# A change to a kernel

A Trainium2 kernel in Tile. Each change is traced through the code before it is run; then its result is given, and at the end why.

## The inputs

From the reference program:

~~~python
D_MODEL = 1024
BATCH = 1
SEQ = 512
DEPTH = 2
DEEPNORM_ALPHA = (2.0 * DEPTH) ** 0.25
DEEPNORM_BETA = (8.0 * DEPTH) ** -0.25
LN_EPS = 1e-5
N_ATTN_HEADS = 8
REL_BUCKETS = 32
REL_MAX_DIST = 2048
A_HEADS = 8
A_HEAD_DIM = D_MODEL // 16
A_WIDTH = A_HEADS * A_HEAD_DIM
A_PATTERNS = ((128, 1), (512, 4), (2048, 16))
A_BLOCK = 128
B_HEADS = 4
B_HEAD_DIM = D_MODEL // 8
B_WIDTH = B_HEADS * B_HEAD_DIM
B_CHUNK = 128
B_CONV = 4
AB_AQ = 0
AB_AK = AB_AQ + A_WIDTH
AB_AV = AB_AK + A_WIDTH
AB_BQ = AB_AV + A_WIDTH
AB_BK = AB_BQ + B_WIDTH
AB_BV = AB_BK + B_WIDTH
AB_BO = AB_BV + B_WIDTH
AB_BI = AB_BO + B_WIDTH
AB_BF = AB_BI + B_HEADS
AB_PROJ = AB_BF + B_HEADS
AB_MIX = A_WIDTH + B_WIDTH
C_HEADS = 8
C_GROUPS = 2
C_HPG = C_HEADS // C_GROUPS
C_HEAD_DIM = D_MODEL // 8
C_WIDTH = C_HEADS * C_HEAD_DIM
CMP_BLOCK = 32
CMP_STRIDE = 16
CMP_HIDDEN = 256
SLC_BLOCK = 64
SLC_TOP_N = 16
WIN = 512
C_QBLOCK = 64
C_OFF_KV = C_WIDTH
C_PROJ = C_OFF_GATE + 3 * C_HEADS
~~~

The reference program's inputs, by name, type and shape:

~~~text
x: float32 [1, 512, 1024]
rel_bias: float32 [32, 8]
ln_g: float32 [2, 2, 1024]
ln_b: float32 [2, 2, 1024]
ab_w_in: float32 [1, 1024, 3592]
ab_gate_b: float32 [1, 8]
ab_conv: float32 [1, 4, 1024]
ab_head_norm: float32 [1, 512]
ab_w_out: float32 [1, 1024, 1024]
c_w_in: float32 [1, 1024, 2584]
c_gate_b: float32 [1, 24]
c_cmp_pos: float32 [1, 2, 32, 128]
c_cmp_w1: float32 [1, 2, 4096, 256]
c_cmp_w2: float32 [1, 2, 256, 128]
c_w_out: float32 [1, 1024, 1024]
moe_wr_g: float32 [2, 1024, 4]
moe_br_g: float32 [2, 4]
moe_wr_e: float32 [2, 4, 1024, 4]
moe_br_e: float32 [2, 4, 4]
moe_w_gate: float32 [2, 16, 1024, 512]
moe_w_up: float32 [2, 16, 1024, 512]
moe_w_down: float32 [2, 16, 512, 1024]
~~~

## The kernel

This version passes the check below. Parts that the changes do not touch are left out, as marked.

~~~python
import math
from contextlib import ExitStack
import concourse.bass as bass
import concourse.tile as tile
from concourse import mybir
from concourse._compat import with_exitstack
F32 = mybir.dt.float32
F32R = mybir.dt.float32r
BF16 = mybir.dt.bfloat16
I32 = mybir.dt.int32
AF = mybir.ActivationFunctionType
OP = mybir.AluOpType
# ... lines 13 to 16 left out
S, D, P = 512, 1024, 128
NB = S // P
KT = D // P
E, H = 16, 512
# ... lines 21 to 30 left out
RING, RA, SPLITS = 9, 4, 4
def view(ap, offset, dims):
    return bass.AP(tensor=ap.tensor, offset=ap.offset + offset, ap=dims)
# ... lines 34 to 37 left out
class Stream:
    def __init__(self, k):
        self.k = k
        self.chunks = []
        self.raw = {}
# ... lines 43 to 48 left out
    def load(self, n, pool, queue=None, tag="raw", room=False):
        if n >= len(self.chunks) or n in self.raw:
            return
        queue = queue or self.k.nc.sync
        if tag == "raw":
            t = pool.tile([P, 4096], F32, name="raw")
            self.raw[n] = [t[:, q * 1024:(q + 1) * 1024] for q in range(4)]
            loads = [queue.dma_start(t[:, i * 2048:(i + 1) * 2048], self.chunks[n][:, i * 2048:(i + 1) * 2048])
                     for i in range(2)]
        else:
            self.raw[n] = [pool.tile([P, 1024], F32, name=tag) for _ in range(4)]
            loads = [queue.dma_start(t, self.chunks[n][:, q * 1024:(q + 1) * 1024])
                     for q, t in enumerate(self.raw[n])]
        for x in loads:
# ... lines 63 to 65 left out
            self.loads.append(x.ins)
    def high(self, n, q, engine=None):
        k = self.k
        h = k.split.tile([P, 1024], F32R, name="sh")
        r = self.raw[n][q]
# ... lines 71 to 75 left out
    def low(self, n, q, engine=None):
# ... lines 77 to 79 left out
        r = self.raw[n][q]
# ... lines 81 to 93 left out
def rsqrt(k, v, n, tag):
    nc = k.nc
    y = k.small.tile([P, n], F32, name=tag + "y", bufs=2)
# ... lines 97 to 101 left out
def ln_stats(k, x, st=None):
    nc = k.nc
    if st is None:
        st = k.small.tile([P, 2, 6], F32, name="lnst", bufs=2)
        for w in range(2):
            nc.vector.bn_stats(st[:, w], x[w])
    mv = k.small.tile([P, 2], F32, name="lnmv", bufs=2)
    nc.vector.bn_aggr(mv, st.rearrange("p a b -> p (a b)"))
    r = k.small.tile([P, 1], F32, name="lnr", bufs=2)
    nc.scalar.activation(r, mv[:, 1:2], AF.Sqrt, bias=k.eps)
    return mv, r
def ln_alone(k, x, t, gb, mv, r):
    nc = k.nc
    for w in range(2):
        c = slice(w * 512, w * 512 + 512)
        nc.vector.scalar_tensor_tensor(t[:, c], x[w], mv[:, 0:1], gb[:, 0, c], op0=OP.subtract, op1=OP.mult)
        if w == 0:
            nc.vector.reciprocal(r, r)
        nc.vector.scalar_tensor_tensor(t[:, c], t[:, c], r, gb[:, 1, c], op0=OP.mult, op1=OP.add)
def ln_scale(k, x, t, mv, r, shared=False):
# ... lines 122 to 125 left out
    b = k.small.tile([P, 1], F32, name="lnb", bufs=2)
# ... lines 127 to 129 left out
def ln_affine(k, t, gb, shared=False):
    nc = k.nc
    c = [slice(w * 512, w * 512 + 512) for w in range(2)]
    for w in range(2):
        nc.vector.tensor_tensor(t[:, c[w]], t[:, c[w]], gb[:, 0, c[w]], op=OP.mult)
    for w in range(2):
        eng = nc.vector if shared and w else nc.gpsimd
        eng.tensor_tensor(t[:, c[w]], t[:, c[w]], gb[:, 1, c[w]], op=OP.add)
# ... lines 138 to 140 left out
        self.before = {}
# ... lines 142 to 160 left out
def bank(k, name):
    return k.ps.tile([P, 512], F32, name=name, bufs={"acc": 2, "s": 2, "pt": 2, "x": 1, "o": 1}[name])
# ... lines 163 to 165 left out
def weights_blocks(k, n, xh, xl, evac):
    nc, st = k.nc, k.stream
    ps = {}
    def step(eb, part):
        q = part
        if part == 0:
            ps[eb] = bank(k, "acc")
# ... lines 173 to 182 left out
def tokens_blocks(k, n, xh, xl, evac):
    nc, st = k.nc, k.stream
    def step(tb):
        ps = bank(k, "acc")
# ... lines 187 to 202 left out
def out_blocks(k, n, yh, yl, evac, ahead=True, pairs=(), parted=False):
    nc, st = k.nc, k.stream
    banks = {}
    def step(tb, w, part=None):
        if not part:
            banks[tb, w] = bank(k, "acc")
        ps = banks[tb, w]
# ... lines 210 to 219 left out
    def pair(tb):
        ps = [bank(k, "acc") for _ in range(2)]
# ... lines 222 to 237 left out
def out_first(k, n, yh, yl, xsrc, tt):
# ... lines 239 to 242 left out
        nc.vector.scalar_tensor_tensor(t, t, ALPHA, ps, op0=OP.mult, op1=OP.add)
    def residual(j):
        tt.append(k.s["de"[j]].tile([P, 2, D], F32, name="s"))
        nc.gpsimd.dma_start(tt[j], view(xsrc, j * 256 * D, [[D, P], [P * D, 2], [1, D]]))
    return residual, out_blocks(k, n, yh, yl, evac, parted=True)
def out_second(k, n, yh, yl, tt, which, moe):
    nc = k.nc
    gb = k.s["a"].tile([P, 2, D], F32, name="s")
    nc.gpsimd.dma_start(gb, view(k.gb, which * 2 * D, [[0, P], [D, 2], [1, D]]))
    rows = [tt[tb // 2][:, tb % 2] for tb in range(NB)]
    st = {}
    def evac(tb, w, c, ps):
        nc.vector.tensor_tensor(rows[tb][:, c], rows[tb][:, c], ps, op=OP.add)
        if w == 0:
            st[tb] = k.small.tile([P, 2, 6], F32, name="lnst", bufs=2)
# ... lines 258 to 260 left out
    with k.order:
        for tb in range(NB + 1):
# ... lines 263 to 280 left out
            if tb:
                ln_affine(k, rows[tb - 1], gb, end)
# ... lines 283 to 285 left out
def small_proj(k, w, m, xh, xl):
# ... lines 287 to 291 left out
    ps = bank(k, "acc")
# ... lines 293 to 295 left out
def softmax(k, Pt, i, sp, bias, mul=None):
# ... lines 297 to 299 left out
    st = k.small.tile([P, 2], F32, name="smx", bufs=8)
# ... lines 301 to 308 left out
def turned(k, Pt, kb, halves=False):
    nc = k.nc
    n = 512 - P * kb
    pp = bank(k, "pt")
    for i in range(kb, NB):
        nc.tensor.transpose(pp[:, P * (i - kb):P * (i - kb) + P], Pt[:, POFF[i] + P * kb:POFF[i] + P * kb + P], k.ident)
    if halves and kb < NB - 1:
        pt = [k.w2.tile([P, 512], F32R, name="w2k") for _ in range(2)]
        nc.scalar.copy(pt[0][:, :n], pp[:, :n])
        nc.vector.tensor_tensor(pt[1][:, :n], pp[:, :n], pt[0][:, :n].bitcast(F32), op=OP.subtract)
        return pt
    pt = k.w2.tile([P, 512], F32, name="w2k")
    nc.scalar.copy(pt[:, :n], pp[:, :n])
    return pt
# ... lines 323 to 348 left out
def raw_halves(k):
    t = k.rawA.tile([P, 2, 4, S], F32R, name="raw")
    return t[:, 0], t[:, 1]
def bias_tables(k, a):
    nc = k.nc
    t = k.s["d"].tile([32, 4, NY], F32, name="s")
    rb = k.small.tile([32, 8], F32, name="rb")
    nc.gpsimd.dma_start(t[:, 0], a["oneh"])
    nc.gpsimd.dma_start(rb, a["rel_bias"])
    nc.gpsimd.dma_start(t[0:8, 1:3], view(a["radd"], 0, [[0, 8], [NY, 2], [1, NY]]))
# ... lines 359 to 364 left out
    for h in range(8):
        nc.gpsimd.dma_start(k.rows[h].rearrange("w p y -> p w y"), view(k.row, h * 2 * NY, [[0, P], [NY, 2], [1, NY]]))
def bias_tile(k, which, h):
    t = k.bt.tile([P, 512], F32, name="bt")
    k.nc.gpsimd.dma_start(t, view(k.rows[h], which * P * NY + P - 1, [[NY - 1, P], [1, 512]]))
    return t
def transposed(k, t, hi, lo=None, groups=(0, 1)):
    nc = k.nc
    n = t.shape[0]
    for g in groups:
        pp = k.ps.tile([P, 4, P], F32, name="pt", bufs=2)
# ... lines 376 to 380 left out
def mixer_ab(k, a, moe, prefetch):
    nc, st = k.nc, k.stream
    small = k.small
    ch = k.ch_ab
    def slot(n, shape=(P, 4, S), dtype=F32):
        return k.s[n].tile(list(shape), dtype, name="s")
    for n in ch[0:2]:
        t = k.rawA.tile([P, 4096], F32, name="raw")
        st.raw[n] = [t[:, q * 1024:(q + 1) * 1024] for q in range(4)]
    for q in range(4):
        for n in ch[0:2]:
            nc.sync.dma_start(st.raw[n][q], st.chunks[n][:, q * 1024:q * 1024 + 1024])
    st.load(ch[2], k.rawA)
    def loadnext(i):
        if i < len(ch):
            st.load(ch[i], k.rawA)
    cw = small.tile([P, 8, 4], F32, name="convw")
# ... lines 398 to 402 left out
    gbias = small.tile([36, 1], F32, name="gbias")
    nc.gpsimd.dma_start(gbias[0:4], view(a["ab_gate_b"], 0, [[1, 4], [1, 1]]))
    nc.gpsimd.dma_start(gbias[32:36], view(a["ab_gate_b"], 4, [[1, 4], [1, 1]]))
# ... lines 406 to 426 left out
    four = [bank(k, n) for n in ("acc", "acc", "s", "s")]
    with InOrder(k):
        for q in range(4):
            x = st.raw[ch[0]][q].rearrange("p (a b) -> p a b", a=2)
# ... lines 431 to 475 left out
    pc = k.ps.tile([P, 2, NB, 4], F32, name="pt", bufs=2)
    for tb in range(NB):
        nc.tensor.transpose(pc[:, 0, tb], li[:, tb * P:(tb + 1) * P], k.ident[:4, :4])
        nc.tensor.transpose(pc[:, 1, tb], t[:, tb * P:(tb + 1) * P], k.ident[:4, :4])
    cols = small.tile([P, 2, NB, 4], F32, name="gcols")
# ... lines 481 to 483 left out
    nc.gpsimd.dma_start(hgb, view(a["ab_head_norm"], 0, [[0, P], [1, 512]]))
# ... lines 485 to 492 left out
    def mlstm_head(h):
# ... lines 494 to 496 left out
        for sb in range(NB):
# ... lines 498 to 508 left out
            W.append(w)
        for tb in range(NB):
# ... lines 511 to 516 left out
    def mlstm_end():
        r = small.tile([P, 4, NB], F32, name="mr")
        mv = small.tile([P, 4, NB, 2], F32, name="mmv")
        bs = small.tile([P, 4, NB, 6], F32, name="mbs")
        v = small.tile([P, 4, NB], F32, name="mvv")
# ... lines 522 to 533 left out
        for tb in range(NB):
# ... lines 535 to 539 left out
    def mlstm_out(tb):
        pp = k.ps.tile([P, 4, P], F32, name="pt", bufs=2)
# ... lines 542 to 558 left out
    for tb in range(NB):
# ... lines 560 to 565 left out
    class Unit:
# ... lines 567 to 577 left out
        def turn(self, kb):
            return turned(k, self.Pt, kb) if kb < NB else None
# ... lines 580 to 598 left out
    k.right.close()
    prefetch(2)
    out_second(k, ch[9], [yx[0][:, j] for j in range(4)], [yx[1][:, j] for j in range(4)], tt, 0, moe)
def mixer_c(k, a, xs, pre, vv, moe, prefetch):
    nc, st = k.nc, k.stream
    small = k.small
# ... lines 605 to 607 left out
    def slot(n, shape=(P, 4, S), dtype=F32):
        return k.s[n].tile(list(shape), dtype, name="s")
    def loadnext(i):
        if i < len(ch):
            st.load(ch[i], k.rawA)
    wg = k.p5.tile([P, KT, 24], F32, name="p5")
    nc.gpsimd.dma_start(wg, a["cg"])
    gbias = small.tile([24, 1], F32, name="gbc")
    nc.gpsimd.dma_start(gbias, view(a["c_gate_b"], 0, [[1, 24], [1, 1]]))
    pos = small.tile([P, 2, 32], F32, name="cpos")
# ... lines 618 to 620 left out
    fold = small.tile([P, 64], F32, name="fold")
# ... lines 622 to 629 left out
    pg = k.ps.tile([P, NB, 24], F32, name="pt", bufs=2)
    for tb in range(NB):
        nc.tensor.transpose(pg[:, tb], gs[:, tb * P:(tb + 1) * P], k.ident[:24, :24])
    gates = small.tile([P, NB, 24], F32, name="gates")
# ... lines 634 to 637 left out
    for kv in range(2):
# ... lines 639 to 652 left out
        ps = bank(k, "acc")
# ... lines 654 to 666 left out
        pf = k.ps.tile([P, 2, 64], F32, name="pt", bufs=2)
# ... lines 668 to 679 left out
        if kv == 0:
            for hb in range(2):
                nc.tensor.matmul(pc[:, :62], w2[:, 0, hb], u[:, hb], start=hb == 0, stop=hb == 1)
            kc = small.tile([P, 2, 31], F32, name="kcmp")
            nc.vector.tensor_copy(kc, pc[:, :62].rearrange("p (g n) -> p g n", g=2))
        else:
            vc = small.tile([31, 2, P], F32, name="vcmp")
# ... lines 687 to 705 left out
    class Unit:
        def __init__(self, h, br):
            self.h, self.br, self.g = h, br, h // 4
        def scores(self, i):
            h, br = self.h, self.br
            if i == NB - 1:
                self.Pt = k.p5.tile([P, 1280], F32, name="p5")
                if br == 0:
                    head["bt"] = bias_tile(k, 1, h)
                    head["pc"] = small.tile([P, NB, 32], F32, name="pc", bufs=1)
# ... lines 716 to 726 left out
            s2 = small.tile([P, 2], F32, name="smc", bufs=4)
# ... lines 728 to 736 left out
        def turn(self, kb):
            if kb < NB:
                return turned(k, self.Pt, kb, True)
# ... lines 740 to 782 left out
    k.right.close()
    prefetch(2)
    out_second(k, ch[10], [yx[0][:, j] for j in range(4)], [yx[1][:, j] for j in range(4)], tt, 2, moe)
class Moe:
    def __init__(self, k, a, layer):
        self.k, self.a, self.layer = k, a, layer
        nc = k.nc
        self.h = k.hmid[layer]
        self.acc = k.hacc[layer]
        self.last = 3 * E - 2 + layer
        self.wr = k.keep.tile([P, KT, 20], F32, name="wr")
        nc.gpsimd.dma_start(self.wr, a["wr"][layer])
        self.br = k.keep.tile([P, 20], F32, name="br")
        nc.gpsimd.dma_start(self.br, view(a["br"], layer * 20, [[0, P], [1, 20]]))
        self.lg = k.keep.tile([P, NB, 5, 4], F32, name="lg")
        self.pay = k.keep.tile([P, NB, 16, 6], BF16, name="rpay")
        nc.gpsimd.memset(self.pay[:, :, :, 2:3], 0.0)
        for tb in range(NB):
            nc.gpsimd.tensor_copy(self.pay[:, tb, :, 0:2], mid(k.tok[:, tb], 16))
    def prepare(self):
        k, nc = self.k, self.k.nc
        gbt = k.small.tile([P, 2, KT], F32, name="gbt")
        nc.gpsimd.dma_start(gbt, self.a["gbt"][2 * self.layer])
# ... lines 806 to 825 left out
    def scaled(self, tb, t):
# ... lines 827 to 829 left out
        for w in range(2):
            c, ha = slice(w * 512, w * 512 + 512), self.ha[:, (2 * tb + w) % 3]
            nc.scalar.activation(ha, t[:, c], AF.Copy, scale=ALPHA)
            nc.sync.dma_start(self.acc[tb * P:(tb + 1) * P, c], ha)
    def route(self):
        k, nc = self.k, self.k.nc
        sm = k.small
# ... lines 837 to 854 left out
        pp = k.ps.tile([P, 8, 16], F32, name="pt", bufs=2)
        for tb in range(NB):
# ... lines 857 to 859 left out
        for tb in range(NB):
# ... lines 861 to 863 left out
        flags = k.keep.tile([P, 8], I32, name="rfl")
        ox = self.ox.rearrange("p a b -> p (a b)")
        over = ox[:, 124:188].rearrange("p (a e) -> p a e", a=4)
        def later():
            for i, most in enumerate(MOST):
                nc.vector.scalar_tensor_tensor(over[:, i], pp[:, 4], float(most), k.pow2, op0=OP.is_gt, op1=OP.mult)
            nc.vector.tensor_reduce(ox[:, 0:4], over, axis=AX.X, op=OP.add)
# ... lines 871 to 878 left out
            self.flags = {i: nc.values_load(flags[0:1, i:i + 1], engines=(pe, act, dve, pool), min_val=0,
                                            max_val=2 ** E - 1) for i in (0, 3)}
            self.many = {(x, i): nc.values_load(flags[0:1, i:i + 1], engines=(x,), min_val=0, max_val=2 ** E - 1)
# ... lines 882 to 901 left out
        for tb in range(NB):
# ... lines 903 to 914 left out
    def slots(self, e, r, pp, n):
        nc = self.k.nc
        idx, wt = self.got[e]
        if n == 1:
            nc.vector.tensor_scalar(idx[:, r:r + 2], pp, self.k.offs, None, op0=OP.add)
            return
        nc.vector.tensor_reduce(wt[:, r:r + 2], pp.rearrange("p (r a b) -> p r a b", r=2, a=2), axis=AX.X, op=OP.add)
        nc.vector.tensor_scalar(idx[:, r:r + 2], wt[:, r:r + 2, 0], self.k.offs, None, op0=OP.add)
    def place(self):
        return (self.k.small.tile([P, 4], I32, name="idx", bufs=8),
                self.k.small.tile([P, 4, 2], F32, name="wsl", bufs=8))
    def fetch(self, x, idx):
        self.k.nc.gpsimd.indirect_dma_start(out=x, out_offset=None, in_=self.h.rearrange("a (b c) -> (a b) c", b=2),
                                            in_offset=bass.IndirectOffsetOnAxis(ap=idx, axis=0),
                                            bounds_check=2 * S - 1, oob_is_err=False)
    def scatter(self, y, idx):
        return self.k.nc.gpsimd.indirect_dma_start(
            out=self.acc.rearrange("a (b c) -> (a b) c", b=2),
            out_offset=bass.IndirectOffsetOnAxis(ap=idx, axis=0), in_=y, in_offset=None,
            bounds_check=2 * S - 1, oob_is_err=False, compute_op=OP.add)
    def more_than(self, engine, i, e):
        if (engine, i, e) not in self.bit:
            self.bit[engine, i, e] = self.k.nc.snap(self.many[engine, i] & (1 << e))
        return self.bit[engine, i, e] > 0
    def if_more(self, engine, i, e, many, few=None):
        with self.k.tc.If(self.more_than(engine, i, e)) as c:
            many()
        if few:
            with c.Else():
                few()
    def turn(self, x, t):
        nc = self.k.nc
        for r in range(2):
            px = bank(self.k, "pt").rearrange("p (a b) -> p a b", a=4)
            for b in range(4):
                nc.tensor.transpose(px[:, b], x[:, r, b * P:b * P + P], self.k.ident)
            if r:
                nc.vector.tensor_copy(t[:, r], px)
            else:
                nc.scalar.copy(t[:, r], px)
    def up(self, ps, t, r, w):
        for kt in range(KT):
            i, b = divmod(kt, 4)
            for c in range(2):
                self.k.nc.tensor.matmul(ps[c * 64:c * 64 + 64], t[:, r, b, i * 64:i * 64 + 64],
                                        w[c][kt // 2][:, kt % 2 * 512:kt % 2 * 512 + 512], start=kt == 0,
                                        stop=kt == KT - 1)
    def none(self, ps):
        self.k.nc.tensor.matmul(ps, self.zeros[:, 0:P], self.zeros, start=True, stop=True)
    def gated(self, s, ps, weight):
        nc = self.k.nc
        nc.scalar.activation(s, ps[:, 0:256], AF.Silu)
        nc.vector.scalar_tensor_tensor(s, s, weight, ps[:, 256:512], op0=OP.mult, op1=OP.mult)
    def turn_hidden(self, s, h):
        nc = self.k.nc
        pp = bank(self.k, "x").rearrange("p (r a b) -> p r a b", r=2, a=2)
        for r in range(2):
            for b in range(2):
                nc.tensor.transpose(pp[:, r, b], s[:, r, b * P:b * P + P], self.k.ident)
        nc.scalar.copy(h, pp)
    def down(self, py, h, r, chunk):
        for q in range(4):
            c, b = divmod(q, 2)
            for w in range(2):
                self.k.nc.tensor.matmul(py[w * 64:w * 64 + 64], h[:, r, b, c * 64:c * 64 + 64],
                                        chunk[q][:, w * 512:w * 512 + 512], start=q == 0, stop=q == 3)
    def two_rounds(self, e, w, second):
        k, nc = self.k, self.k.nc
        x = self.more
        s = x[:, 0].rearrange("p (r a) -> p r a", r=2)
        idx, wt = self.got[e]
        t = self.xt.tile([P, 2, 4, P], F32, name="xm", bufs=1)
        self.turn(x, t)
        ps = [bank(k, "s") for _ in range(2)]
        self.up(ps[0], t, 0, w)
        second(lambda: self.up(ps[1], t, 1, w), lambda: self.none(ps[1]))
        for r in range(2):
            self.gated(s[:, r], ps[r], wt[:, 2 + r, 1:2])
        h = t[:, 0].rearrange("p (r a) b -> p r a b", r=2)
        self.turn_hidden(s, h)
        py = [bank(k, "s") for _ in range(2)]
        self.down(py[0], h, 0, w[2])
        second(lambda: self.down(py[1], h, 1, w[2]), lambda: self.none(py[1]))
        for r in range(2):
            if r:
                nc.vector.tensor_copy(x[:, r], py[r])
            else:
                nc.scalar.copy(x[:, r], py[r])
        for r in range(2):
            self.scatter(x[:, r], idx[:, 2 + r:3 + r])
    def beyond(self, e):
        k, nc = self.k, self.k.nc
        w = [k.stream.raw[c] for c in k.ch_moe[self.layer][3 * e:3 * e + 3]]
        over = nc.snap(self.flags[0] & (1 << e))
        with k.tc.If(over > 0, label=f"over{self.layer}_{e}"):
            self.two_rounds(e, w, lambda many, few: self.if_more(ORDERED[0], 2, e, many, few))
    def deep(self):
        k, nc = self.k, self.k.nc
        with k.tc.If(self.flags[3] > 0, label=f"deep{self.layer}"):
            for e in range(E):
                w = []
                for c in k.ch_moe[self.layer][3 * e:3 * e + 3]:
                    t = k.moer.tile([P, 4096], F32, name="raw")
                    nc.gpsimd.dma_start(t, k.stream.chunks[c])
                    w.append([t[:, q * 1024:(q + 1) * 1024] for q in range(4)])
                for j in range(2, 4):
                    self.got[e] = self.place()
                    self.one_hot(e, self.oho, j * P)
                    pp = bank(k, "pt")[:, 0:12]
                    self.collect(e, self.oho, pp, 6)
                    self.slots(e, 2, pp, 6)
# ... lines 1026 to 1033 stand in the diff
        pool, tag = ((k.rawA, "raw") if r < RA else (k.moer, "raw") if r < RING - 2 else
                     (k.spare, "raw") if r == RING - 2 else (k.split, "sh"))
        ch = k.ch_moe[self.layer]
        k.stream.load(ch[m], pool, queue, tag, m >= RING)
    def reload(self, m):
        if m + RING < self.last:
            self.load(m + RING)
        elif m % RING >= RA and self.last + m % RING - RA < 3 * E:
            self.load(self.last + m % RING - RA)
    def run(self, following, finish):
        k, nc, st = self.k, self.k.nc, self.k.stream
        pe, act, dve, pool = ORDERED + (mybir.EngineType.Pool,)
        self.rows = [k.moe.tile([P, 2, 512], F32, name=f"rows{i}", bufs=1) for i in range(4)]
        self.more = self.rows[3]
        self.ox = k.moe.tile([P, 2, P], F32, name="hs", bufs=2)
        self.oho = k.early.tile([P, NB, 2 * P], BF16, name="oho", bufs=1)
        self.zeros = k.small.tile([P, 512], BF16, name="zeros")
        self.iota = k.small.tile([P, 2 * P], BF16, name="iota")
        self.xt = k.early
        self.got = {}
        self.oh, self.x, self.s = {}, {}, {}
        self.load(RING - 1)
        with k.order:
            nc.gpsimd.memset(self.zeros, 0.0)
            nc.vector.tensor_copy(self.iota.rearrange("p (r i s) -> p r i s", r=2, i=2),
                                  k.iota.rearrange("p (r s) -> p r s", r=2)[:, :, None].to_broadcast([P, 2, 2, 64]))
            later, weights = self.route()
            for e in range(2):
                self.got[e] = self.place()
                self.hot(e, False)
                pp = bank(k, "ox"[e])[:, 0:2]
                self.collect(e, self.oh[e], pp, 1)
                self.slots(e, 0, pp, 1)
                self.fetch_rounds(e)
            nc.gpsimd.memset(self.oho, 0.0)
            self.load(RING - 2, nc.gpsimd)
# ... lines 1070 to 1085 stand in the diff
        self.oh[e] = self.k.small.tile([P, NB, 2 * P], BF16, name="oh", bufs=2)
        self.one_hot(e, self.oh[e])
        if more:
            self.beyond_hot(e)
    def beyond_hot(self, e):
        self.if_more(ORDERED[2], 0, e, lambda: self.one_hot(e, self.oho, P))
    def find(self, e):
        pp = bank(self.k, "o")
        self.collect(e, self.oh[e], pp[:, 0:12], 6)
        self.collect(e, self.oho, pp[:, 12:24], 6)
        if e > 1:
            self.got[e] = self.place()
        self.slots(e, 0, pp[:, 0:12], 6)
        self.if_more(ORDERED[2], 0, e, lambda: self.slots(e, 2, pp[:, 12:24], 6))
    def fetch_rounds(self, e):
        x, idx = self.rows[e % 3], self.got[e][0]
        for r in range(2):
            self.fetch(x[:, r], idx[:, r:r + 1])
    def fetch_beyond(self, e):
        idx = self.got[e][0]
        def rounds():
            for r in range(2):
                self.fetch(self.more[:, r], idx[:, 2 + r:3 + r])
        self.if_more(mybir.EngineType.Pool, 0, e, rounds)
    def turned(self, e):
        self.x[e] = self.xt.tile([P, 2, 4, P], F32, name="xt", bufs=1)
        self.turn(self.rows[e % 3], self.x[e])
    def step(self, e, following):
        k, nc, st = self.k, self.k.nc, self.k.stream
        pe, act, dve, pool = ORDERED + (mybir.EngineType.Pool,)
        chunks = k.ch_moe[self.layer]
        n = e + 1
        final = e == E - 1
        def lows(*parts):
            for f in following:
# ... lines 1121 to 1145 stand in the diff
                nc.vector.tensor_tensor(t[:, 1, r], py, t[:, 0, r].bitcast(F32), op=OP.subtract)
            elif r:
                nc.vector.tensor_copy(y[r], py)
            else:
                nc.scalar.copy(y[r], py)
        if e >= 0:
# ... lines 1152 to 1166 stand in the diff
            self.if_more(pe, 1, n, lambda: self.up(ps[1], self.x[n], 1, w), lambda: self.none(ps[1]))
# ... lines 1168 to 1174 stand in the diff
            keep(1, py)
            if not final:
                k.tc.declare_no_dep(self.scatter(y[1], idx[:, 1:2]).ins, added.ins, reason="other tokens")
            if e + 4 < E:
                self.fetch_rounds(e + 4)
# ... lines 1180 to 1199 stand in the diff
                pp = bank(k, "pt")
                for tb in range(NB):
                    nc.tensor.matmul(pp[:, tb * P:tb * P + P], self.oh[E - 1][:, tb, r * P:r * P + P], ident,
                                     start=True, stop=True)
                nc.scalar.copy(self.t[:, 2048 + r * 512:2560 + r * 512], pp)
            for f in following:
                for q in range(4):
                    st.high(f, q)
    def load_back(self, *blocks, after=None):
        for tb in range(*blocks):
            x = self.k.nc.sync.dma_start(self.accs[:, tb], self.acc[tb * P:(tb + 1) * P, :])
            if after:
                self.k.tc.add_manual_dep(x.ins, after.name, mybir.DependencyInfo(
                    mybir.DependencyClass.NoSync, mybir.DependencyReason.DATA), reason="issue order")
    def tail(self, t, acc, gb, emit):
        k, nc = self.k, self.k.nc
        ps, stats, rows = {}, {}, {}
        alone = 0 if self.layer == 0 else NB - 1
        banks = (("s", "s"), ("x", "o")) + ((("s", "s"), ("x", "o")), (("acc", "acc"), ("pt", "pt")))[self.layer]
        by_pe = ((), (1, 2, 3))[self.layer]
        def back(tb):
            ps[tb] = [bank(k, n) for n in banks[tb]]
            for w in range(2):
                if tb in by_pe:
                    nc.tensor.matmul(ps[tb][w], k.ident, acc[:, tb, w * 512:w * 512 + 512], start=True, stop=False)
            for r in range(2):
                for half in range(2):
                    for w in range(2):
                        p, c = slice(w * 64, w * 64 + 64), half * 1024 + r * 512
                        o = 2048 + r * 512 + tb * P
                        nc.tensor.matmul(ps[tb][w], t[p, o:o + P], t[p, c:c + 512],
                                         start=r == half == 0 and tb not in by_pe, stop=r == half == 1)
        def add(tb):
            rows[tb] = ps[tb] if tb in by_pe else halves(acc[:, tb])
            if tb not in by_pe:
                for w in range(2):
                    nc.vector.tensor_tensor(rows[tb][w], rows[tb][w], ps[tb][w], op=OP.add)
        def scale(tb):
            if tb != alone:
                ln_scale(k, rows[tb], acc[:, tb], *stats[tb])
        def affine(tb):
            if tb == alone:
                ln_alone(k, rows[tb], acc[:, tb], gb, *stats[tb])
            else:
                ln_affine(k, acc[:, tb], gb)
        def stats_(tb):
            stats[tb] = ln_stats(k, rows[tb])
        first, rest, products, end = emit
        soon = self.layer == 0
        back(0)
        back(1)
        add(0)
        stats_(0)
        scale(0)
        back(2)
        if soon:
            affine(0)
            first(0, acc[:, 0])
        add(1)
        for tb in range(1, NB + 2):
            if tb < NB:
                stats_(tb)
            if soon and 1 < tb <= NB:
                first(tb - 1, acc[:, tb - 1])
            if tb < NB:
                scale(tb)
                if not soon and tb + 2 < NB:
                    back(tb + 2)
                if tb + 1 < NB:
                    add(tb + 1)
            if not soon and tb <= NB:
                affine(tb - 1)
                first(tb - 1, acc[:, tb - 1])
            if tb > 1:
                end(tb - 2)
            if tb <= NB:
                rest(tb - 1)
                if soon and tb < NB:
                    affine(tb)
                products(tb - 1)
# ... lines 1280 to 1282 left out
def trunk(ctx, tc, a, out, upto=4):
# ... lines 1284 to 1287 left out
    k.gb = a["gb"]
    k.stream = st = Stream(k)
    moe_aps = [[a["moe"][l, e, j] for e in range(E) for j in range(3)] for l in range(2)]
    k.ch_ab = st.add([a["xT"]] + [a["abw"][j] for j in range(7)] + [a["abo"][j] for j in range(2)])
    k.ch_moe = [st.add(moe_aps[0])]
# ... lines 1293 to 1295 left out
    k.ch_moe.append(st.add(moe_aps[1]))
    dram = ctx.enter_context(tc.tile_pool(name="dram", bufs=1, space=DRAM))
    k.hmid = [dram.tile([S, D], F32, name=f"hmid{i}") for i in range(2)]
    k.hacc = [dram.tile([S, D], F32, name=f"hacc{i}") for i in range(2)]
    k.h1 = dram.tile([S, D], F32, name="h1")
    k.row = dram.tile([8, 2, NY], F32, name="row")
    k.rows = [dram.tile([2, P, NY], F32, name=f"rows{h}") for h in range(8)]
    const = ctx.enter_context(tc.tile_pool(name="const", bufs=1))
    k.keep = ctx.enter_context(tc.tile_pool(name="keep", bufs=1))
    k.split = ctx.enter_context(tc.tile_pool(name="split", bufs=SPLITS))
    k.rawA = ctx.enter_context(tc.tile_pool(name="rawA", bufs=RA))
    k.ps = ctx.enter_context(tc.tile_pool(name="ps", bufs=1, space=PSUM))
    def pool(stack, name, bufs=1, side="left"):
        return stack.enter_context(tc.tile_pool(name=name, bufs=bufs, side=side, reuse_waits="tile"))
    def mixer_pools(tag, slots):
        left, right = ExitStack(), ExitStack()
        k.small = pool(left, "small" + tag)
        k.s = {n: pool(left, "slot" + n + tag) for n in slots}
        k.xa = pool(left, "xa" + tag)
        for n, b in (("ya", 1), ("e8", 1), ("p5", 2), ("w2", 5), ("bt", 2)):
            setattr(k, n, pool(right, n + tag, b, "right"))
        k.left, k.right = left, right
    def moe_raw(tag):
        k.right = ExitStack()
        k.moer = pool(k.right, "moer" + tag, RING - RA - 2, "right")
    def moe_pools(tag):
        k.left = ExitStack()
        k.small = pool(k.left, "smallm" + tag)
        k.moe = pool(k.left, "moe" + tag)
        k.early = pool(k.left, "early" + tag)
        k.spare = pool(k.left, "spare" + tag)
# ... lines 1327 to 1336 left out
    def close():
        k.left.close()
        k.right.close()
    mixer_pools("0", "abcde")
    jp = k.w2.tile([P, P], I32, name="w2k")
# ... lines 1342 to 1344 left out
    k.before = const.tile([P, P], BF16, name="before")
    nc.vector.tensor_scalar(k.before, jp, 0.0, None, op0=OP.is_ge)
# ... lines 1347 to 1350 left out
    k.pow2 = const.tile([P, E], F32, name="pow2")
    for e in range(E):
# ... lines 1353 to 1364 left out
    m0 = Moe(k, a, 0)
    mixer_ab(k, a, m0, prefetch(m0, "0"))
    k.left.close()
    if upto < 2:
        k.right.close()
        nc.sync.dma_start(out, k.hmid[0])
        return
    def second_gb(layer, slot):
        t = slot.tile([P, 2, D], F32, name="s")
        k.gb_load = nc.sync.dma_start(t, view(k.gb, (2 * layer + 1) * 2 * D, [[0, P], [D, 2], [1, D]])).ins
        return t
    def write(tb, t):
        for w in range(2):
            c = slice(w * 512, w * 512 + 512)
            nc.sync.dma_start(out[tb * P:(tb + 1) * P, c], t[:, c])
    to_out = (write,) + (lambda tb: None,) * 3
    x = {}
    def to_mixer_c():
        close()
        mixer_pools("1", SL)
        gb = second_gb(0, k.s["a"])
        x["s"] = [tuple(k.xa.tile([P, 4, S], F32R, name=n) for n in "hl"), raw_halves(k)]
        XH, XL = ([x["s"][kt // 4][i][:, kt % 4] for kt in range(KT)] for i in range(2))
        vv = x["vv"] = [k.s[n].tile([P, NB - 1, 512], F32R, name="s") for n in "bc"]
        vv.append(k.s["c"].tile([P, 512], F32, name="v"))
        pp, ps = {}, {}
        def first(tb, t):
            nc.gpsimd.dma_start(k.h1[tb * P:(tb + 1) * P, :], t)
            c = slice(tb * P, (tb + 1) * P)
            for g in range(2):
                pp[g] = k.ps.tile([P, 4, P], F32, name="pt", bufs=2)
                for j in range(4):
                    nc.tensor.transpose(pp[g][:, j], t[:, (4 * g + j) * P:(4 * g + j + 1) * P], k.ident)
                nc.scalar.copy(x["s"][g][0][:, :, c], pp[g])
        def rest(tb):
            c = slice(tb * P, (tb + 1) * P)
            for h, lo in x["s"]:
                g = 0 if h is x["s"][0][0] else 1
                nc.vector.tensor_tensor(lo[:, :, c], pp[g], h[:, :, c].bitcast(F32), op=OP.subtract)
        def products(tb):
            n = k.ch_c[0]
            c = slice(tb * P, (tb + 1) * P)
            ps[tb] = bank(k, "acc")
            for lo_part in range(2):
                for q in range(4):
                    h, lo = st.get(n, q)
                    for kt in (2 * q, 2 * q + 1):
                        e = slice(kt % 2 * 512, kt % 2 * 512 + 512)
                        if lo_part:
                            nc.tensor.matmul(ps[tb], XL[kt][:, c], h[:, e], start=False, stop=kt == KT - 1)
                        else:
                            nc.tensor.matmul(ps[tb], XH[kt][:, c], h[:, e], start=kt == 0, stop=False)
                            nc.tensor.matmul(ps[tb], XH[kt][:, c], lo[:, e], start=False, stop=False)
                    if lo_part and tb == NB - 1:
                        st.split(n + 1, q)
            if tb == 1:
                st.load(k.ch_c[1], k.rawA)
        def end(tb):
            if tb == NB - 1:
                nc.scalar.copy(vv[2], ps[tb])
            else:
                nc.scalar.copy(vv[0][:, tb], ps[tb])
                nc.vector.tensor_tensor(vv[1][:, tb], ps[tb], vv[0][:, tb].bitcast(F32), op=OP.subtract)
        return gb, (first, rest, products, end)
    moe_pools("0")
    if upto < 3:
        def fin():
            close()
            mixer_pools("1", SL)
            return second_gb(0, k.s["a"]), to_out
        m0.run(k.ch_c[:1], fin)
        return
    m0.run(k.ch_c[:1], to_mixer_c)
    for j in (2, 3):
        st.load(k.ch_c[j], k.rawA)
    m1 = Moe(k, a, 1)
    mixer_c(k, a, x["s"], [], x["vv"], m1, prefetch(m1, "1"))
    k.left.close()
    if upto < 4:
        k.right.close()
# ... lines 1445 to 1458 stand in the diff
    dist = S - 1 - y
    n = np.maximum(dist, 0)
    nf = np.maximum(n, 1).astype(np.float64)
    large = 16 + np.floor(np.log(nf / 16) / math.log(2048 / 16) * 16 + 1e-9).astype(np.int64)
    bucket = np.where(n < 16, n, np.minimum(large, 31))
    oneh = (np.arange(32)[:, None] == bucket[None]).astype(np.float32)
    count = (dist <= 128).astype(np.int64) + (dist % 4 == 0) + (dist % 16 == 0)
    count = np.where(dist >= 0, count, 0)
    ra = np.where(count > 0, -np.log(np.maximum(count, 1)), BIG)
    rc = np.where(dist >= 0, 0.0, BIG)
    return oneh, np.stack([ra, rc]).astype(np.float32)
def _layout(i):
    import numpy as np
    c = np.ascontiguousarray
    f = {n: np.asarray(v) for n, v in i.items()}
    def rows(w):
        return w.reshape(-1, P, w.shape[-1]).transpose(1, 0, 2)
    w = rows(f["ab_w_in"][0])
    cols = [1536, 2048, 2560, 3072, 0, 512, 1024]
    a = {
        "xT": c(rows(f["x"][0].T).reshape(P, 4096)),
        "x": c(f["x"][0]),
        "abw": c(np.stack([w[:, :, j:j + 512].reshape(P, 4096) for j in cols])),
        "abg": c(w[:, :, 3584:]),
        "abo": c(np.stack([rows(f["ab_w_out"][0][j:j + 512]).reshape(P, 4096) for j in (512, 0)])),
        "ab_gate_b": c(f["ab_gate_b"][0]),
        "convw": c(f["ab_conv"][0].T.reshape(8, P, 4).transpose(1, 0, 2)),
        "ab_head_norm": c(f["ab_head_norm"][0]),
        "rel_bias": c(f["rel_bias"]),
        "gb": c(np.stack([f["ln_g"].reshape(4, D), f["ln_b"].reshape(4, D)], 1)),
    }
    w = rows(f["c_w_in"][0])
    pick = [np.r_[1792:2048, 2304:2560], np.arange(1024, 1536), np.r_[1536:1792, 2048:2304], np.arange(0, 512),
            np.arange(512, 1024)]
    a["cw"] = c(np.stack([w[:, :, j].reshape(P, 4096) for j in pick]))
    a["cg"] = c(w[:, :, 2560:])
    a["cwo"] = c(np.stack([rows(f["c_w_out"][0][j:j + 512]).reshape(P, 4096) for j in (0, 512)]))
    a["c_gate_b"] = c(f["c_gate_b"][0])
    a["cpos"] = c(f["c_cmp_pos"][0].transpose(2, 0, 1))
    a["cw1"] = c(f["c_cmp_w1"][0].reshape(2, 2, 16, P, 256).transpose(0, 1, 3, 2, 4).reshape(4, P, 4096))
    a["cw2"] = c(f["c_cmp_w2"][0].reshape(2, 2, P, P).transpose(2, 0, 1, 3))
    wr = np.concatenate([f["moe_wr_g"], f["moe_wr_e"].transpose(0, 2, 1, 3).reshape(2, D, 16)], -1)
    a["wr"] = c(wr.reshape(2, KT, P, 20).transpose(0, 2, 1, 3))
    a["br"] = c(np.concatenate([f["moe_br_g"], f["moe_br_e"].reshape(2, 16)], -1))
    m = np.empty((2, E, 3, P, 4096), f["moe_w_gate"].dtype)
    for j, n in enumerate(("moe_w_gate", "moe_w_up")):
        v = f[n].reshape(2, E, KT, P, 2, 256).transpose(0, 1, 4, 3, 2, 5)
        m[:, :, 0:2].reshape(2, E, 2, P, KT, 2, 256)[:, :, :, :, :, j] = v
    m[:, :, 2] = f["moe_w_down"].reshape(2, E, 4, P, D).transpose(0, 1, 3, 2, 4).reshape(2, E, P, 4096)
    a["moe"] = m
    a["gbt"] = c(a["gb"].reshape(4, 2, KT, P).transpose(0, 3, 1, 2))
    a["oneh"], a["radd"] = _constants()
    return a
def kernel(**inputs):
    import concourse.bacc as _bacc
    import concourse.tile as _tile
    from concourse import mybir as _mybir
    from concourse.bass_utils import run_bass_kernel_spmd as _run
    nc = _bacc.Bacc("TRN2", target_bir_lowering=False, num_devices=1)
    arrays = _layout(inputs)
    a = {n: nc.dram_tensor(n, v.shape, _mybir.dt.from_np(v.dtype), kind="ExternalInput").ap()
         for n, v in arrays.items()}
    out = nc.dram_tensor("out", (S, D), F32, kind="ExternalOutput").ap()
    with _tile.TileContext(nc, schedule_with_timeline_sim=True) as tc:
        trunk(tc, a, out)
    r = _run(nc, [arrays], core_ids=[0])
    return r.results[0]["out"].reshape(1, S, D)
~~~

## The check

Each version is built for the chip and then run in the instruction-level simulator with its race detector on. The run must end, and the outputs must be finite and agree with the reference within bounds. A version can fail by a data race, a semaphore race, a deadlock, NaN or inf, wrong values, a read of memory that it has not written, or a refusal by the build. The simulator fills memory that was never written with NaN and refuses most reads of bytes that still belong to an earlier tile. Tile gives a tile its slot at its first write; tiles of one tag take their slots in the order in which the code first writes them, while other ready work may be reordered; a deadlock over slots is found when the kernel is built.

## Change 1, to the kernel above

~~~diff
--- before.py
+++ after.py
@@ -1026,8 +1026,6 @@
                     for r in range(2):
                         self.fetch(self.more[:, r], self.got[e][0][:, 2 + r:3 + r])
                     self.two_rounds(e, w, lambda many, few: many())
-            for tb in range(2):
-                nc.gpsimd.dma_start(self.accs[:, tb], self.acc[tb * P:(tb + 1) * P, :])
     def load(self, m, queue=None):
         k = self.k
         r = m % RING if m < self.last else RA
@@ -1070,16 +1068,14 @@
             ex = later()
             self.turned(0)
             weights(ex)
-            for e in range(2):
-                self.beyond_hot(e)
-                self.find(e)
+            self.beyond_hot(0)
         self.order = InOrder(k, ORDERED + (pool,))
         with self.order:
             for e in range(-1, E):
                 self.step(e, following)
-            self.deep()
         gb, emit = finish()
-        self.load_back(2, NB, after=k.gb_load)
+        if not self.layer:
+            self.load_back(2, NB, after=k.gb_load)
         with self.order:
             self.tail(self.t, self.accs, gb, emit)
     def hot(self, e, more=True):
@@ -1121,25 +1117,25 @@
                 for q in range(*parts):
                     st.low(f, q)
         if e >= 0:
-            k.tc.mark_branch_hint_location(f"over{self.layer}_{e}", "LikelyTaken", [pe])
+            k.tc.mark_branch_hint_location(f"deep{self.layer}" if e == E - 2 else f"over{self.layer}_{e}",
+                                           "LikelyTaken", [pe])
+            if e + 4 < E:
+                self.find(e + 4)
             if final:
                 lows(0, 2)
             h = k.moe.tile([P, 2, 2, P], F32, name="hm", bufs=1)
             self.turn_hidden(self.s[e], h)
-            if e + 4 < E:
-                self.find(e + 4)
+            if n < E:
+                self.turned(n)
             if e + 5 < E:
                 self.hot(e + 5)
             down = st.raw[chunks[3 * e + 2]]
             idx = self.got[e][0]
             if final:
-                self.load_back(0, 2)
+                self.load_back(0, (2, NB)[self.layer])
                 t = self.t[:, 0:2048].rearrange("p (a r b) -> p a r b", a=2, r=2)
             else:
                 y = [k.moe.tile([P, 512], F32, name=f"y{r}", bufs=1) for r in range(2)]
-        else:
-            self.hot(2)
-            self.hot(3, False)
         def keep(r, py):
             if final:
                 nc.scalar.copy(t[:, 0, r], py)
@@ -1152,15 +1148,22 @@
             py = bank(k, "s")
             self.down(py, h, 0, down)
             keep(0, py)
+            if e == E - 2:
+                added = self.scatter(y[0], idx[:, 0:1])
         if n < E:
             w = [st.raw[c] for c in chunks[3 * n:3 * n + 2]]
             ps = [bank(k, "acc") for _ in range(2)]
             s = self.s[n] = k.moe.tile([P, 2, 256], F32, name="hs", bufs=2)
+            self.up(ps[0], self.x[n], 0, w)
+            if e < 0:
+                self.find(0)
+                self.hot(2, False)
             wt = self.got[n][1]
-            self.up(ps[0], self.x[n], 0, w)
             self.gated(s[:, 0], ps[0], wt[:, 0, 1:2])
         if e >= 0:
             self.beyond(e)
+            if e == E - 2:
+                self.deep()
             self.reload(3 * e)
             self.reload(3 * e + 1)
         if n < E:
@@ -1168,7 +1171,7 @@
             self.fetch_beyond(n)
             self.gated(s[:, 1], ps[1], wt[:, 1, 1:2])
         if e >= 0:
-            if not final:
+            if e < E - 2:
                 added = self.scatter(y[0], idx[:, 0:1])
             py = bank(k, "s")
             self.if_more(pe, 1, e, lambda: self.down(py, h, 1, down), lambda: self.none(py))
@@ -1180,20 +1183,23 @@
             self.reload(3 * e + 2)
         if final:
             lows(2, 4)
-        if e + 2 < E:
-            self.turned(e + 2)
         if e < 0:
-            self.find(2)
-            self.beyond_hot(3)
-            self.find(3)
-            for m in (2, 3):
-                self.fetch_rounds(m)
-            self.hot(4)
+            for m in range(1, 4):
+                self.beyond_hot(m)
+                self.find(m)
+                if m > 1:
+                    self.fetch_rounds(m)
+                if m < 3:
+                    self.hot(m + 2, False)
+            self.beyond_hot(4)
         if e == E - 2:
             self.accs = k.rawA.tile([P, NB, D], F32, name="raw")
             for f in following:
                 st.load(f, k.rawA)
             self.t = k.rawA.tile([P, 4096], F32R, name="raw")
+            if self.layer:
+                self.gb = k.moer.tile([P, 4096], F32, name="raw")[:, 0:2 * D].rearrange("p (a b) -> p a b", a=2)
+                nc.sync.dma_start(self.gb, view(k.gb, 6 * D, [[0, P], [D, 2], [1, D]]))
             ident = k.small.tile([P, P], BF16, name="beats")
             nc.vector.tensor_copy(ident, k.ident)
             for r in range(2):
@@ -1445,14 +1451,13 @@
         nc.sync.dma_start(out, k.hmid[1])
         return
     def to_end():
-        close()
-        left = k.left = ExitStack()
-        k.small = pool(left, "smalle")
-        gb = second_gb(1, pool(left, "gbe"))
-        return gb, to_out
+        k.left.close()
+        k.left = ExitStack()
+        k.small = pool(k.left, "smalle")
+        return m1.gb, to_out
     moe_pools("1")
     m1.run([], to_end)
-    k.left.close()
+    close()
 def _constants():
     import numpy as np
     y = np.arange(NY)
~~~

### Trace

1. The hunks, in order.
- `deep`: drops two gpsimd loads of `self.accs`.
- `run`: `beyond_hot(0)` replaces two `beyond_hot`/`find` pairs. `self.deep()` leaves the end of the loop. `load_back(2, NB)` is for layer 0 only.
- `step`, top: the hint names `deep` at e=14. `find(e + 4)` comes before `turn_hidden`, and `turned(n)` follows it (tag `xt`). `load_back(0, 4)` covers layer 1 in the final step.
- `step`, middle: at e=14 the scatter of `y[0]` comes early. For e<0, `find(0)` and `hot(2, False)` sit between `up` and `gated`. `self.deep()` now follows `beyond(14)`.
- `step`, end: a loop over m=1..3 of `beyond_hot`, `find`, `fetch_rounds`, `hot`, then `beyond_hot(4)`. Layer 1 takes one `moer` tile for `self.gb`.
- `to_end`: closes only the left pools and returns `m1.gb`. The right side closes after `m1.run`.

2. One-hot tiles: tag `oh` has 2 slots. Before the steps `hot(0)` and `hot(1)` fill them. In step -1, `find(0)` reads `oh[0]`, then `hot(2, False)` takes its slot. In the loop m=1: `find(1)`, then `hot(3)` takes the slot of `oh[1]`. At m=2: `find(2)`, then `hot(4)`. At m=3: `find(3)`. Step 0 runs `find(4)`, then `hot(5)` takes the slot of `oh[3]`. Each find comes before its slot's next writer.

3. Is the shared `oho` consistent with its expert? `beyond_hot(0)`, `find(0)`, `beyond_hot(1)`, `find(1)`, up to `beyond_hot(3)`, `find(3)`, `beyond_hot(4)`. Step 0 does `find(4)`, then `hot(5)` with `more=True`. Where its `beyond_hot` block is taken, every find sees its own expert's one-hot, and elsewhere the same flag skips `slots(e, 2, ...)`, so this holds.

4. Does `wt[:, 0, 1:2]` exist for expert 0 at `gated`? The early `slots(e, 0, pp, 1)` returns after writing `idx` only. `find(0)` calls `slots(0, 0, ..., 6)`, which writes `wt[:, 0:2]`, and now stands before `gated`. `got[0]` is kept because of `if e > 1`, and `wt` is taken after. That closes it.

5. Tag `xt` has one slot. `x[0]` is turned in `run` and read by both `up` calls of step -1. Step 0 then turns `rows[1]` into `x[1]`. `fetch_rounds(4)` later in step 0 overwrites `rows[4 % 3]`, which is `rows[1]`, after `turned(1)`. In step -1 `fetch_rounds(3)` overwrites `rows[0]`, already turned by `turned(0)`. A middle trip, e=7: `turned(8)` reads `rows[2]`, and `fetch_rounds(11)` then writes `rows[2]`. The order is right.

6. Where do the last chunks of layer 0 live when `deep` now runs? `RING, RA` are 9 and 4, and `moer` has RING - RA - 2 = 3 slots of tag `raw`. `last` = 3*16 - 2 + 0 = 46. Chunks with m % 9 in 4, 5, 6 go to `moer`: 40, 41, 42. At e=13, `reload(40)`: 49 is not below 46, 40 % 9 = 4, so `load(46)`, whose r is RA and whose pool is `moer`. `reload(41)`: 41 % 9 = 5, so `load(47)`, also `moer`. So at e=14 the three slots hold 42, 46 and 47.

7. Who still reads those? In step 14, n=15 and `w` is chunks 45 and 46. `up(ps[0], ...)` comes before `deep`. `self.if_more(pe, 1, n, lambda: self.up(ps[1], self.x[n], 1, w), ...)` comes after it, as does `beyond(15)`. Chunk 47 is `down` of step 15, also after. Only chunk 42 is finished, by `beyond(14)`.

8. What does `deep` ask for? For each expert it makes three `k.moer.tile([P, 4096], F32, name="raw")`, each written by a gpsimd DMA, and keeps all three in `w` until `two_rounds`. First tile: the slot of 42. Second tile: needs the slot of 46 or 47. Neither is released until matmuls that stand after `deep` in the code.

9. Could those later matmuls be issued first? The steps run under `self.order = InOrder(k, ORDERED + (pool,))`, and a Tile `If` is scheduled as one unit, with nothing from outside interleaved. PE's work inside `deep` comes before its `up(ps[1], ...)`. The second weight load waits for a release behind the same block. The body of `InOrder` is left out, but its name and the unit rule point one way. Could the slots go the other way, with `deep`'s tiles first? No: 46 and 47 are written at e=13, and tiles of one tag are first written in code order. So the wait is circular, whether or not the flag is set at run time, since slots are assigned at build.

10. Layer 1: `last` = 47. `reload(40)` loads 47 into `moer`; `reload(41)` would need 48 < 48 and loads nothing. Free at `deep`: the slots of 41 and 42, two of them. Three tiles must live together, and chunk 47 is read in step 15. The same cycle arises. Before the change `deep` ran after step 15, when all three slots were free.

11. A second fault at the same place: `deep` executes `self.got[e] = self.place()` in Python for every e. Afterwards `fetch_beyond(15)`, `beyond(15)` and step 15's `idx = self.got[e][0]` name tiles whose writes sit inside the `deep` block, columns 2:4 only. The final scatter or the gathers and weights of expert 15 would then use columns 0:2, never written in that tile. Only a version that got built would meet this.

12. Row accumulation order: the `accs` loads dropped from `deep` are covered by `load_back(0, 2)` in the final step, which follows `deep` in code. Layer 1 takes all four blocks there, so `load_back(2, NB)` is not missed. No fault.

13. `self.gb` in layer 1: [P, 4096] sliced to 2*D = 2048 columns and viewed as [P, 2, D]; the source dims are [P],[2],[D] at offset 6*D, equal to (2*1+1)*2*D. Right bytes. `moer` stays open until the new `close()`. Its slot request follows `deep`'s.

14. Weighing: the slot cycle in `moer` is certain on every schedule and is met at build, in layer 0 already. The misnamed `got[15]` comes later and is masked. The forecast is a deadlock over slots.

Verdict before the run: it deadlocks (chance of passing: 4 in 100).

### Result

The version deadlocked.

~~~text
DeadlockException: Deadlock detected!
Tile rpay_10763 (needed by I-10764, InstMemset from kernel.py::799) is waiting for a slot of tag 'rpay' (without tag= or offset=, a tile's tag is its name) of pool 'keep' (bufs=1); all of that tag's slots are held by rpay_163.
Tile raw_6695 (needed by I-6694, BassTileConditionalBlock from kernel.py::1013) is waiting for a slot of tag 'raw' (without tag= or offset=, a tile's tag is its name) of pool 'moer0' (bufs=3); only 2 of that tag's slots are held (by raw_6473, raw_6529), but this control-flow block can't start until as many are free as its body uses.
If the tiles on a line above must be live at the same time, raise bufs= for their tag or give some of them another tag.
  line 1527, in kernel: with _tile.TileContext(nc, schedule_with_timeline_sim=True) as tc:
~~~

## Trying a fix

Steps 6 to 10 found this: `raw_6695`, the body of the `If` at line 1013, wants all 3 slots of `moer0`, while `raw_6473` and `raw_6529` (likely chunks 46 and 47) wait on work behind it. `rpay_10763` is downstream. Step 11's `got[15]` fault remains behind it. The repair must supply three places without late chunks.

~~~diff
--- before.py
+++ after.py
@@ -1011,13 +1011,15 @@
     def deep(self):
         k, nc = self.k, self.k.nc
+        got, self.got = self.got, {}
         with k.tc.If(self.flags[3] > 0, label=f"deep{self.layer}"):
+            raw = [p.tile([P, 4096], F32, name="raw") for p in (k.rawA, k.rawA, k.moer)]
+            own = self.place()
             for e in range(E):
                 w = []
-                for c in k.ch_moe[self.layer][3 * e:3 * e + 3]:
-                    t = k.moer.tile([P, 4096], F32, name="raw")
+                for t, c in zip(raw, k.ch_moe[self.layer][3 * e:3 * e + 3]):
                     nc.gpsimd.dma_start(t, k.stream.chunks[c])
                     w.append([t[:, q * 1024:(q + 1) * 1024] for q in range(4)])
                 for j in range(2, 4):
-                    self.got[e] = self.place()
+                    self.got[e] = own
                     self.one_hot(e, self.oho, j * P)
                     pp = bank(k, "pt")[:, 0:12]
@@ -1027,4 +1029,5 @@
                         self.fetch(self.more[:, r], self.got[e][0][:, 2 + r:3 + r])
                     self.two_rounds(e, w, lambda many, few: many())
+        self.got = got
     def load(self, m, queue=None):
         k = self.k
@@ -1133,5 +1136,4 @@
             idx = self.got[e][0]
             if final:
-                self.load_back(0, (2, NB)[self.layer])
                 t = self.t[:, 0:2048].rearrange("p (a r b) -> p a r b", a=2, r=2)
             else:
@@ -1163,4 +1165,6 @@
         if e >= 0:
             self.beyond(e)
+            if final:
+                self.load_back(0, (2, NB)[self.layer])
             if e == E - 2:
                 self.deep()
~~~

At `deep`, layer 0 has three free `rawA` slots and one in `moer`; layer 1 has two and two. Two `rawA` tiles and one `moer` tile, reused for every expert, fit both. One reused `place()` pair limits `idx` and `wsl`, and restoring `got` mends step 11. The loads of `accs` now follow the scatter of `beyond(15)`, which layer 1 would otherwise miss. Left-out helpers and the new order of the early steps remain risks, smaller than the case for passing. Chance of passing: 77 in 100.

The patched version passed the check.

The run confirms that the patched version builds and passes; it was not run on a chip. Two of the three weight tiles now come from `rawA`, so the body wants one slot of `moer`, and `deep` stays in step 14. Given up are `deep`'s rotating index tiles and the final step's early `accs` loads. No run tested the three weight tiles, the one `place()` pair or the moved loads alone. "which layer 1 would otherwise miss" is too narrow: layer 0's blocks 0 and 1 had the same order, in the kernel above too.

## Why change 1 failed

The rule that decides is the message's own: a control-flow block whose tiles of a tag are all first written in its body, as here, cannot start until as many slots of that tag are free as its body uses. A release that has to be issued after the block therefore cannot serve it. Here the matmuls that release the late chunks follow `deep` under `InOrder`; that it keeps them behind the block is inferred, since its body is left out. Before the change `deep` followed step 15, when every late chunk had been used, so the whole of `moer` was free to its body.

On a chip. The build stops while the instructions are being ordered, so no program exists and nothing reaches a chip.

The trace in hindsight. The forecast was right. Steps 6 to 8 decided it: three tiles wanted, one free slot.

Step 9 is false in "The second weight load waits for a release behind the same block": the `BassTileConditionalBlock` itself waits, so no load in the body is reached. Step 9's reading of the left-out `InOrder` was a guess, so step 14's "certain on every schedule" claims more than the printed lines show.

Step 11 is partly false in "The final scatter or the gathers and weights of expert 15 would then use columns 0:2". `fetch_rounds(15)` is called in step 11 of the loop, `wt` is taken before `deep`, and step 15 scatters neither `y[0]` (`if e < E - 2`) nor `y[1]` (`if not final`), so nothing reads columns 0:2 of the replaced tiles. The harm is in columns 2:4, which `fetch_beyond(15)` and `beyond(15)` read and only the `deep` block writes. The replaced `got[15]` is otherwise a real second fault, not run. The patched version lacks it, through `self.got = got`.

Step 12's "No fault" overlooks `beyond(15)`. In the failing version layer 1 loads all four blocks before that scatter, where the kernel above loaded blocks 2 and 3 after it. If expert 15's block is taken, its sums can be missed. No run shows whether the check's inputs take it; the patched version loads afterwards.

Step 10's layer 1 count holds, not run.

To carry over. When a Tile `If` block is moved earlier, count the slots its body uses per tag against those that can be free before the block starts, treating the block as one unit. Also check which Python-side names its body rebinds for later code.
